# A change to a kernel

A Trainium2 kernel in Tile. Each change is traced through the code before it is run; then its result is given, and at the end why.

## The inputs

From the reference program:

~~~python
D_MODEL = 1024
BATCH = 1
SEQ = 1024
DEPTH = 1
HEAD_DIM = 64
N_Q_HEADS = 8
N_KV_HEADS = 2
Q_REP = N_Q_HEADS // N_KV_HEADS
ATTN_WIDTH = N_Q_HEADS * HEAD_DIM
KV_WIDTH = N_KV_HEADS * HEAD_DIM
WINDOW = 128
ATTN_BLOCK = 128
N_GMLP_GROUPS = 8
GMLP_WIDTH = D_MODEL - ATTN_WIDTH
GMLP_GROUP_DIM = GMLP_WIDTH // N_GMLP_GROUPS
CHUNK = 128
MIX_WIDTH = ATTN_WIDTH + GMLP_WIDTH
IN_WIDTH = ATTN_WIDTH + 2 * KV_WIDTH + 2 * GMLP_WIDTH
N_EXPERTS = 32
TOP_K = 4
D_FF = D_MODEL
SWIGLU_LIMIT = 7.0
SWIGLU_ALPHA = 1.702
MOE_BLOCK = 128
LN_EPS = 1e-5
DEEPNORM_ALPHA = (2.0 * DEPTH) ** 0.25
DEEPNORM_BETA = (8.0 * DEPTH) ** -0.25
NEG_INF = -1e30
kernel_name = "hybrid_swa_sink_gmlp_moe_deepnorm"
~~~

The reference program's inputs, by name, type and shape:

~~~text
x: float32 [1, 1024, 1024]
w_in: float32 [1, 1024, 1792]
b_in: float32 [1, 1792]
sinks: float32 [1, 8]
ln_v_g: float32 [1, 512]
ln_v_b: float32 [1, 512]
w_spatial: float32 [1, 8, 128, 128]
b_spatial: float32 [1, 8, 128]
w_out: float32 [1, 1024, 1024]
b_out: float32 [1, 1024]
ln1_g: float32 [1, 1024]
ln1_b: float32 [1, 1024]
w_router: float32 [1, 1024, 32]
b_router: float32 [1, 32]
w_gate: float32 [1, 32, 1024, 1024]
b_gate: float32 [1, 32, 1024]
w_up: float32 [1, 32, 1024, 1024]
b_up: float32 [1, 32, 1024]
w_down: float32 [1, 32, 1024, 1024]
b_down: float32 [1, 32, 1024]
ln2_g: float32 [1, 1024]
ln2_b: float32 [1, 1024]
~~~

## The kernel

This version passes the check below. Parts that the changes do not touch are left out, as marked.

~~~python
import math
from contextlib import ExitStack
import concourse.bass as bass
import concourse.tile as tile
from concourse import mybir
from concourse._compat import with_exitstack
F32 = mybir.dt.float32
F32R = mybir.dt.float32r
F16 = mybir.dt.float16
I32 = mybir.dt.int32
AF = mybir.ActivationFunctionType
OP = mybir.AluOpType
AX = mybir.AxisListType
PSUM = bass.MemoryType.PSUM
DRAM = bass.MemoryType.DRAM
S, D, NB = 1024, 1024, 8
# ... lines 17 to 21 left out
NE = 32
# ... lines 23 to 25 left out
CAP = [256, 244, 216, 204, 192, 186, 180, 172, 164, 160, 154, 150, 148, 144, 140, 136,
# ... lines 27 to 42 left out
CAP = [CAP[r] for r in ORDER]
NFL = NE * 12
def whole(m):
    return (m + 15) // 16 * 16
class Layer:
    def __init__(self, tc, ctx, a):
        self.tc, self.nc, self.a = tc, tc.nc, a
        self.base = ctx.enter_context(tc.tile_pool(name="base", bufs=1))
        self.dram = ctx.enter_context(tc.tile_pool(name="dram", bufs=1, space=DRAM))
    def consts(self):
# ... lines 53 to 78 left out
        nc.gpsimd.tensor_scalar(self.dummy[:, 1:2], self.dummy[:, 0:1], -1.0, None, op0=OP.mult)
# ... lines 80 to 114 left out
    def mixer(self):
# ... lines 116 to 123 left out
        with ExitStack() as right:
            def pool(n):
                return right.enter_context(tc.tile_pool(name=n, bufs=1, side="right"))
            self.pl = pool("pl")
            with ExitStack() as main:
                self.px, self.pwt = (main.enter_context(tc.tile_pool(name=n, bufs=1, side="right")) for n in ("px", "pwt"))
                raw = ExitStack()
                self.prw = raw.enter_context(tc.tile_pool(name="prw", bufs=1, side="right"))
                self.project(raw)
        self.pb = self.left.enter_context(tc.tile_pool(name="pb", bufs=1))
# ... lines 134 to 137 left out
    def project(self, raw):
        tc, nc, a = self.tc, self.nc, self.a
        px, pl, pwt, prw, ps = self.px, self.pl, self.pwt, self.prw, self.ps
# ... lines 141 to 151 left out
        def split_w(n):
            t = RW.pop(n)
# ... lines 154 to 160 left out
            W.setdefault(units[n][0], []).append((wh, wl))
# ... lines 162 to 170 left out
        def t_mm(i):
            h = seq[i][0]
            (wh, wl), = W.pop(i)
            pt = ps.tile([128, 512], F32, name="psp", bufs=2)
# ... lines 175 to 179 left out
        def t_out(i, pt):
# ... lines 181 to 183 left out
            if pc[0] == "q":
                nc.scalar.activation(self.q[:, c, hs], pt, AF.Identity, bias=self.bT[:, c:c + 1])
            elif pc == "k":
                for z in range(2):
                    zs = slice(64 * z, 64 * z + 64)
                    nc.vector.tensor_scalar(self.kbd[zs, z, hs], pt[zs], self.bT[zs, c:c + 1], None, op0=OP.add)
            elif pc == "v":
                vt = pl.tile([128, 4, 128], F32, name="vt", bufs=1)
                nc.scalar.activation(vt.rearrange("p a b -> p (a b)"), pt, AF.Identity, bias=self.bT[:, c:c + 1])
                def back():
                    pv = ps.tile([128, 4, 128], F32, name="pst", bufs=2)
                    for t in range(4):
                        nc.tensor.transpose(pv[:, t], vt[:, t], self.iden)
                    nc.vector.tensor_copy(self.v[:, 4 * h:4 * h + 4], pv)
                slots.setdefault(i + 1, []).append(back)
            else:
                nc.scalar.activation(self.u[:, c - 6, hs], pt, AF.Gelu_apprx_tanh, bias=self.bT[:, c:c + 1])
        def m_block(i, t, w):
            h, pc = seq[i]
            b, n = 4 * h + t, int(pc[1])
            pm = ps.tile([128, 512], F32, name="psp", bufs=2)
            ts = slice(128 * t, 128 * t + 128)
            for k in range(8):
                wh, wl = w[k // 4]
                nc.tensor.matmul(pm[:, :256], xh[h, k][:, ts], wh[:, k % 4], start=(k == 0), stop=False)
                nc.tensor.matmul(pm[:, :256], xl[h, k][:, ts], wh[:, k % 4], start=False, stop=False)
                nc.tensor.matmul(pm[:, :256], xh[h, k][:, ts], wl[:, k % 4], start=False, stop=(k == 7))
            g = self.g[:, b, 256 * n:256 * n + 256]
            nc.vector.tensor_add(g, pm[:, :256], self.bvg[:, 256 * n:256 * n + 256])
# ... lines 213 to 216 left out
        def ln1(b):
# ... lines 218 to 221 left out
            nc.vector.tensor_reduce(st[:, 0], g, axis=AX.X, op=OP.add)
            nc.vector.tensor_scalar(st[:, 1], st[:, 0], 1.0 / 64, None, op0=OP.mult)
            nc.vector.tensor_sub(g, g, bc(st[:, 1]))
            nc.scalar.activation(sq, g, AF.Square)
        def ln2(b):
            g, st, sq = LN[b]
            nc.vector.tensor_reduce(st[:, 2], sq, axis=AX.X, op=OP.add)
            nc.vector.tensor_scalar(st[:, 2], st[:, 2], 1.0 / 64, EPS, op0=OP.mult, op1=OP.add)
            nc.gpsimd.tensor_tensor(st[:, 3], st[:, 2], self.mhalf, op=OP.pow)
        def ln3(b):
            g, st, sq = LN.pop(b)
# ... lines 233 to 236 left out
        slots = {}
        def later(i, f, *x):
            slots.setdefault(i, []).append(lambda: f(*x))
# ... lines 240 to 272 left out
        for i, (h, pc) in enumerate(seq):
# ... lines 274 to 279 left out
            else:
                w = W.pop(i)
# ... lines 282 to 299 left out
            for f in slots.pop(i, []):
# ... lines 301 to 319 left out
    def stages(self):
        nc, a, p, ps = self.nc, self.a, self.pk, self.ps
# ... lines 322 to 331 left out
        def scores_mm(b, c):
            k0 = max(b - 1, 0) * 128
            nk = 256 if b else 128
            pp = PS[b, c] = ps.tile([128, 2, 256], F32, name="psc", bufs=2)
            nc.tensor.matmul(pp[:, :, :nk], self.q[:, c, 128 * b:128 * b + 128], self.kbd[:, :, k0:k0 + nk],
                             start=True, stop=True)
        def scores_max(b, c):
# ... lines 339 to 344 left out
            s, st, pp = P[b], ST[b], PS.pop((b, c))
            for z in range(2):
                i = 2 * c + z
                nc.vector.tensor_tensor_reduce(out=s[:, c, z, :nk], in0=pp[:, z, :nk], in1=m0, scale=0.125,
                                               scalar=self.sink[:, i:i + 1], op0=OP.add, op1=OP.max,
                                               accum_out=st[:, 0, i:i + 1])
        def exps(b):
            nk = 256 if b else 128
            s, st = P[b], ST[b]
            nc.vector.tensor_scalar(st[:, 1], st[:, 0], -1.0, None, op0=OP.mult)
            nc.vector.tensor_add(st[:, 2], self.sink, st[:, 1])
            for i in range(8):
                nc.scalar.activation(s[:, i // 2, i % 2, :nk], s[:, i // 2, i % 2, :nk], AF.Exp, bias=st[:, 1, i:i + 1],
                                     accum_out=st[:, 3, i:i + 1])
            nc.scalar.activation(st[:, 2], st[:, 2], AF.Exp)
        def weigh(b):
            nk = 256 if b else 128
            s, st = P[b], ST.pop(b)
            nc.vector.tensor_add(st[:, 4], st[:, 3], st[:, 2])
            nc.vector.reciprocal(st[:, 4], st[:, 4])
            for i in range(8):
                nc.vector.tensor_scalar(s[:, i // 2, i % 2, :nk], s[:, i // 2, i % 2, :nk], st[:, 4, i:i + 1], None,
                                        op0=OP.mult)
        def turn(b):
            s = P.pop(b)
            for i, kb in blocks(b):
                for z in range(2):
                    pp = ps.tile([128, 4, 128], F32, name="pst", bufs=2)
# ... lines 373 to 375 left out
                    nc.scalar.copy(t, pp)
# ... lines 377 to 380 left out
        def attend_mm(b):
            mh, ml = mixed(b)
            po = PS[b] = ps.tile([128, 4, 128], F32, name="pso", bufs=2)
            n = len(blocks(b))
            for i, kb in blocks(b):
                for z in range(2):
                    nc.tensor.matmul(po[64 * z:64 * z + 64], self.v[:, kb, 64 * z:64 * z + 64], PT.pop((b, i, z)),
                                     start=(i == 0), stop=(i == n - 1))
            nc.scalar.copy(mh[:, 0:4], po)
        def attend_ml(b):
            mh, ml = MX[b]
            nc.vector.tensor_sub(ml[:, 0:4], PS.pop(b), mh[:, 0:4].bitcast(F32))
        def gate(b):
            mh, ml = mixed(b)
            pg = ps.tile([128, 4, 128], F32, name="pso", bufs=2)
# ... lines 396 to 404 left out
        def gate_cp(b):
            mh, ml = mixed(b)
            sg = PS.pop((b, "g"))
            nc.scalar.copy(mh[:, 4:8], sg)
            nc.vector.tensor_sub(ml[:, 4:8], sg, mh[:, 4:8].bitcast(F32))
        for f in (scores_mm, scores_max, exps, gate_cp, weigh, turn, attend_mm, attend_ml, gate):
            setattr(self, f.__name__, f)
    def start_out(self):
        tc, nc, a = self.tc, self.nc, self.a
        pt = self.pt = self.left.enter_context(tc.tile_pool(name="pt", bufs=1))
# ... lines 415 to 424 left out
    def weights(self):
# ... lines 426 to 428 left out
        def wo_split(m):
            w = self.wo[m]
            n, cs = m // 4, slice(128 * (m % 4), 128 * (m % 4) + 128)
            nc.scalar.activation(woh[n][:, :, cs], w, AF.Copy)
            nc.vector.tensor_sub(wol[n][:, :, cs], w, woh[n][:, :, cs].bitcast(F32))
            if m < 3:
                self.wo.append(self.wo_piece(m + 5))
# ... lines 436 to 442 left out
    def blocks(self):
        nc, a = self.nc, self.a
        pb, pt, ps = self.pb, self.pt, self.ps
# ... lines 446 to 448 left out
        l1g = self.row(pb, "ln1_g", D)
        l1b = self.row(pb, "ln1_b", D)
# ... lines 451 to 453 left out
        H, PO, HT, PL, TK, P3, HI = {}, {}, {}, {}, {}, {}, {}
# ... lines 455 to 458 left out
        def out_mm(b, n, ks=(4, 5, 6, 7, 0, 1, 2, 3)):
            mh, ml = MX[b]
            if 4 in ks:
                PO[b, n] = ps.tile([128, 512], F32, name="psp", bufs=2)
# ... lines 463 to 467 left out
        def out_add(b, n):
            x = XB[b]
            cs = slice(512 * n, 512 * n + 512)
            nc.vector.tensor_add(x[:, cs], PO.pop((b, n)), x[:, cs])
            if n == 0:
                HT[b] = pb.tile([128, 2, 6], F32, name="bn", bufs=2), pb.tile([128, 4], F32, name="mv", bufs=2)
            nc.vector.bn_stats(HT[b][0][:, n], x[:, cs])
            if n:
                self.scale1(*HT[b])
# ... lines 477 to 491 stand in the diff
                if b == NB - 2:
                    nc.vector.tensor_mul(x, x, l1g)
                nc.vector.tensor_add(x, x, l1b)
# ... lines 495 to 502 stand in the diff
        def norm3a(b):
            hi = HI[b] = pt.tile([128, 2, D], F16, name="t4k", bufs=3)
            nc.scalar.activation(hi[:, 0], XB[b], AF.Copy, scale=HS)
        def norm3b(b, keep=True):
            h, hi = XB[b], HI.pop(b)
            nc.vector.scalar_tensor_tensor(hi[:, 1], h, HS, hi[:, 0], op0=OP.mult, op1=OP.subtract,
                                           accum_out=self.FH[:, b:b + 1])
            nc.sync.dma_start(self.htab[128 * b:128 * b + 128], hi.rearrange("p a d -> p (a d)"))
            if keep:
                keep_h(b)
        def keep_h(b):
            h = XB[b]
            rows = slice(128 * b, 128 * b + 128)
            nc.sync.dma_start(self.h32[rows], h)
            ha = pt.tile([128, D], F32, name="t4k", bufs=3)
            if b < NB - 2:
                nc.gpsimd.tensor_scalar(ha, h, ALPHA, None, op0=OP.mult)
            else:
                nc.scalar.mul(ha, h, ALPHA)
            nc.sync.dma_start(self.acc[rows], ha)
        def route1(b, ns=(0, 1)):
# ... lines 524 to 527 left out
            for n in ns:
                pp = ps.tile([128, 4, 128], F32, name="psc", bufs=2)
# ... lines 530 to 532 left out
                nc.scalar.copy(hT[:, 4 * n:4 * n + 4], pp)
        def route2(b):
            hT = H.pop(b)
            pp = PL[b] = ps.tile([128, 512], F32, name="pst", bufs=2)
# ... lines 537 to 547 left out
        def route3a(b):
            p2 = ps.tile([128, 512], F32, name="psc", bufs=2)
            nc.tensor.matmul(p2[:, :32], PL.pop(b), self.i4, start=True, stop=True)
# ... lines 551 to 555 left out
            nc.gpsimd.tensor_scalar(gt[:, 32:33], t8[:, 0:1], -1.0, None, op0=OP.mult)
            TK[b] = gt, t8, lg
        def route3b(b):
            gt, t8, lg = TK[b]
            nc.scalar.activation(gt[:, 0:32], lg, AF.Exp, bias=gt[:, 32:33])
            nc.scalar.activation(gt[:, 36:40], t8[:, 0:4], AF.Exp, bias=gt[:, 32:33], accum_out=gt[:, 33:34])
# ... lines 562 to 571 left out
        def route4a(b):
            mk = self.M[:, b]
            p3 = P3[b] = ps.tile([128, 512], F32, name="pst", bufs=2)
# ... lines 575 to 579 left out
        def route4p(b):
# ... lines 581 to 583 left out
            nc.vector.scalar_tensor_tensor(sk[:, 0:32], P3.pop(b)[:, :32], 1.0, self.M[:, b], op0=OP.add, op1=OP.mult)
        def route4g(b):
# ... lines 586 to 588 left out
            nc.vector.scalar_tensor_tensor(gt[:, 0:32], gt[:, 0:32], gt[:, 34:35], self.M[:, b], op0=OP.mult, op1=OP.mult)
            nc.vector.tensor_copy(sk[:, 32:64], gt[:, 0:32])
            nc.vector.tensor_sub(gt[:, 0:32], gt[:, 0:32], sk[:, 32:64])
            nc.vector.tensor_scalar(sk[:, 64:96], gt[:, 0:32], G2S, None, op0=OP.mult)
        def early_p(b):
            sk = TK[b][1]
            nc.vector.tensor_tensor(self.prod[:, 0], sk[:, None, 0:32].to_broadcast([128, 2, NE]), self.SR, op=OP.mult)
            nc.vector.tensor_reduce(self.PE[:, b], self.prod[:, 0], axis=AX.X, op=OP.max)
        def route5(b):
            p4 = ps.tile([128, 1024], F16, name="pst", bufs=2)
            nc.tensor.transpose(p4[:96, :128], TK.pop(b), self.iden16)
# ... lines 600 to 606 left out
        for b in range(NB - 1):
# ... lines 608 to 612 left out
            do(norm1, b - 1)
# ... lines 614 to 667 left out
        norm1(b - 1)
# ... lines 669 to 676 left out
        self.places(0, b - 2)
        out_mm(b, 1, (0, 1, 2, 3))
        route1(b - 1)
        self.out.close()
        self.open_more()
        self.loads()
# ... lines 683 to 694 stand in the diff
        norm3a(b)
# ... lines 696 to 709 stand in the diff
        self.places(b - 1, b)
        self.hi(0, 1)
        route4p(b)
        early_p(b)
        self.places(b, b + 1)
        self.rows()
        self.lo(0, 0)
# ... lines 717 to 723 stand in the diff
        for i in (b - 2, b - 1, b):
            route5(i)
        self.loads()
    def open_raw(self):
        p = self.praw = self.held.enter_context(self.tc.tile_pool(name="praw", bufs=1, side="right"))
# ... lines 729 to 739 left out
        self.FL = p.tile([128, NFL], F32, name="FL")
# ... lines 741 to 744 left out
        pv = self.ps.tile([128, 512], F32, name="pst", bufs=2)
        for j in range(2):
            nc.tensor.matmul(pv[:, NE * j:NE * j + NE], self.sel[:32, 0, j:j + 1].to_broadcast([32, 128]), self.iden16[:32, :NE],
                             start=True, stop=True)
        nc.vector.tensor_copy(self.SR, pv[:, :2 * NE].rearrange("p (a e) -> p a e", e=NE))
        self.loads()
    def open_more(self):
# ... lines 752 to 754 left out
        self.XT = [p.tile([128, 2 * D], F16, name=f"xg{i}") for i in range(2)]
        self.nxg = 0
    def choose1(self, b):
        nc = self.nc
        pr = self.pr = self.ps.tile([128, 512], F32, name="pso", bufs=2)
        nc.tensor.matmul(pr[:96, :NE], self.ones16[:, :96], self.cum[:, b], start=True, stop=True)
        for g in range(3):
            nc.tensor.matmul(pr[32 * g:32 * g + 32, 64:65], self.cum[:, b], self.ones16[:, 0:1], start=True, stop=True,
                             tile_position=(0, 32 * g))
    def choose2(self):
        nc, p, pr = self.nc, self.pk, self.pr
# ... lines 766 to 768 left out
        nc.vector.tensor_copy(row, pr[:96, :NE])
        nc.vector.tensor_copy(w[:, 0:1], pr[:96, 64:65])
        nc.vector.scalar_tensor_tensor(eq, row, w[:, 0:1], self.tri, op0=OP.is_equal, op1=OP.mult)
        nc.vector.scalar_tensor_tensor(eq, row, w[:, 0:1], eq, op0=OP.is_gt, op1=OP.add, accum_out=w[:, 1:2])
# ... lines 773 to 778 left out
    def chosen(self):
        nc, p, ps = self.nc, self.base, self.ps
        w, sel = self.chw, self.sel
        pe = ps.tile([128, 512], F32, name="pso", bufs=2)
# ... lines 783 to 785 left out
        nc.vector.scalar_tensor_tensor(w[:32, 2:3], sel[:32, 0, 1:2], -1.0, sel[:32, 0, 0:1], op0=OP.mult, op1=OP.add)
        self.bump = p.tile([32, 3, NE], F16, name="bump")
        for g in range(3):
            nc.vector.tensor_scalar(self.bump[:, g], self.iden[:32, :NE], w[:32, 2:3], 2048.0, op0=OP.mult, op1=OP.mult)
    def ahead(self, b0, b1):
        nc, n = self.nc, b1 - b0
        pv = self.ps.tile([128, 4, 128], F32, name="pso", bufs=2)
        for i in range(n):
            nc.tensor.matmul(pv[:, i // 4, 8 * (i % 4):8 * (i % 4) + 6], self.TS[:, b0 + i],
                             self.sel.rearrange("p a e -> p (a e)"), start=True, stop=True)
        for i in range(0, n, 4):
            m = min(4, n - i)
            v = pv[:, i // 4, :8 * m].rearrange("p (b q) -> p b q", q=8)
# ... lines 799 to 808 left out
    def rows(self):
        nc = self.nc
        ways = []
        for j, o in ((0, 0), (0, 128), (1, 0)):
            ways.append((j, o, min(whole(CAP[j]) - o, 128), self.ps.tile([128, 512], F32, name="pso" if j == 0 else "psc", bufs=2)))
# ... lines 814 to 817 left out
                    nc.tensor.matmul(pt[:m, 0:2], self.iden16[:, :m], self.dum16, start=True, stop=False)
                nc.tensor.matmul(pt[:m, 0:2], self.OHE[:, b, c:c + m], self.V[:, b, 0], start=False, stop=(b == NB - 1))
        for j, o, m, pt in ways:
            t = self.praw.tile([128, 4], F32, name="ixf", bufs=4)
            ix = self.IDX[j, o] = self.praw.tile([128, 1], I32, name="ix", bufs=16)
            nc.vector.tensor_copy(t[:m, 0:2], pt[:m, 0:2])
# ... lines 824 to 830 stand in the diff
            for b in range(NB):
                self.nc.tensor.matmul(pt[:m, 4 * i:4 * i + 4].rearrange("p (a c) -> p a c", c=2), self.OHE[:, b, c:c + m],
                                      self.cols(b, j), start=(b == 0), stop=(b == NB - 1))
        for i, (j, o, m) in enumerate(ways):
            self.weight(j, o, m, pt[:, 4 * i:4 * i + 4])
    def weight(self, j, o, m, src):
        nc, p = self.nc, self.praw
        t = p.tile([128, 4], F32, name="ixf", bufs=4)
        nc.scalar.copy(t[:m, 2:3], src[:m, 2:3])
        gw = self.GW[j, o] = p.tile([128, 1], F32, name="gw", bufs=16)
        nc.scalar.activation(gw[:m], src[:m, 3:4], AF.Identity, scale=1.0 / G2S, bias=t[:m, 2:3])
    def index(self, j, o, m, src):
# ... lines 843 to 845 left out
        nc.scalar.activation(t[:m, 0:1], src[:m, 0:1], AF.Identity, bias=self.dummy[:m, 0:1])
        nc.scalar.activation(ix[:m], src[:m, 1:2], AF.Identity, scale=self.dummy[:m, 1:2], bias=t[:m, 0:1])
    def gather(self, j, o, m, x=None):
        if x is None:
            x = self.XT[self.nxg % 4]
# ... lines 851 to 854 left out
    def hi(self, i, z):
        if z == 0:
            self.W[i] = self.WT[self.nth[i] % 3]
        self.nc.scalar.activation(self.W[i][:, 0, 4 * z:4 * z + 4], self.RAW[i, z], AF.Copy, scale=WS)
    def lo(self, i, z):
        t = self.W[i][:, :, 4 * z:4 * z + 4]
        self.nc.vector.scalar_tensor_tensor(t[:, 1], self.RAW.pop((i, z)), WS, t[:, 0], op0=OP.mult, op1=OP.subtract,
                                            accum_out=self.FL[:, self.nfl:self.nfl + 1])
        self.nfl += 1
    def plan(self):
        pieces, at = self.pieces, self.at = [], {}
# ... lines 866 to 871 stand in the diff
                if t % 2:
                    seq += prev[t // 2:t // 2 + 1]
        s, e = NE - 2, NE - 1
        seq += [("g", s, 0), ("d", s - 2, 0), ("u", s, 0), ("d", s - 2, 1), ("g", s, 1), ("d", s - 1, 0), ("u", s, 1),
                ("d", s - 1, 1), ("g", e, 0), ("d", s, 0), ("d", s, 1), ("u", e, 0), ("g", e, 1), ("u", e, 1), None,
                ("d", e, 0), ("d", e, 1)]
        for pc in seq:
            if pc:
                at[pc] = len(pieces)
            pieces.append(pc or (None, 0, 0))
# ... lines 882 to 888 left out
    def loads(self, most=NFL):
        nc, a, E, BI = self.nc, self.a, self.E, self.BI
        end = len(self.halves)
        while self.summed and end <= self.nld < min(self.nfl + len(self.RW), end + NB // 2):
            v = self.nld - end
            w = self.RW[RING[(self.nld - 4) % 7]].rearrange("p (t a) c -> p t (a c)", t=2)
            nc.sync.dma_start(w, self.acc[256 * v:256 * v + 256].rearrange("(t p) c -> p t c", t=2))
            self.X += [w[:, t] for t in range(2)]
            self.nld += 1
        while self.nld < min(self.nfl + len(self.RW), end, most):
            i, z = self.halves[self.nld]
            kind, j, hf = self.pieces[i]
            if j not in E:
                src = self.early[0:1, j:j + 1] if j < 2 else self.slot_e[0:1, j:j + 1]
                E[j] = nc.sync.value_load(src, min_val=0, max_val=NE - 1)
                BI[j] = self.praw.tile([128, 24], F32, name="bi", bufs=6)
                nc.sync.dma_start(BI[j], a["b_e"][bass.ds(E[j], 1)].rearrange("o p c -> p (o c)"))
            w = self.RAW[i, z] = self.RW[self.nld if self.nld < 4 else RING[(self.nld - 4) % 7]]
            nc.sync.dma_start(w, a["w_" + kind][bass.ds(E[j], 1), hf, :, 4 * z:4 * z + 4].rearrange("o p k c -> p (o k) c"))
            self.nld += 1
    def rank(self):
        nc, p, ps = self.nc, self.pm, self.psm
        self.PP = p.tile([128, NB, NE], F16, name="PP")
        w = p.tile([96, 8], F32, name="rkw")
        row = p.tile([128, NE], F32, name="crow")
# ... lines 914 to 920 stand in the diff
        nc.tensor.matmul(pr[:96, 64:65], self.bump.rearrange("p a e -> p (a e)"), self.ones16[:32, 0:1], start=False, stop=True)
        nc.tensor.matmul(pr[:32, 65:66], tot[:, 0], self.ones16[:, 0:1], start=True, stop=True)
        nc.vector.tensor_copy(row, pr[:, :NE])
        nc.vector.tensor_copy(w[:, 0:1], pr[:96, 64:65])
        eq = p.tile([96, NE], F32, name="eq")
        nc.vector.scalar_tensor_tensor(eq, row[:96], w[:, 0:1], self.tri, op0=OP.is_equal, op1=OP.mult)
        nc.vector.scalar_tensor_tensor(eq, row[:96], w[:, 0:1], eq, op0=OP.is_gt, op1=OP.add,
                                       accum_out=w[:, 1:2])
        perm = p.tile([96, 96], F16, name="perm")
        nc.vector.tensor_scalar(perm, self.ibd, w[:, 1:2], None, op0=OP.is_equal)
# ... lines 931 to 937 stand in the diff
        nc.vector.tensor_copy(self.slot_e, pe[0:1, 0:32])
        self.slot_c = p.tile([1, NE], F32, name="slot_c")
        nc.vector.tensor_copy(self.slot_c, pe[0:1, 32:64])
# ... lines 941 to 947 stand in the diff
            for i in range(2):
                nc.scalar.copy(self.V[:, 4 * g:4 * g + 4, 1:, i], pv[:, :, 32 + 32 * i:64 + 32 * i])
    def moe(self):
        tc, nc, a, pm, ps, pmm = self.tc, self.nc, self.a, self.pw, self.psm, self.pm
        IDX, GW, XG, W = self.IDX, self.GW, self.XG, self.W
        XT, HID, YT = {}, {}, {}
        self.XT += [pm.tile([128, 2 * D], F16, name=f"xg{i}") for i in range(2, 4)]
# ... lines 955 to 960 left out
        def onehot(j):
            n = wide(j)
            oh = OH[j] = pm.tile([128, NB, n], F16, name="oh", bufs=1)
            nc.vector.tensor_tensor(oh, self.iota1[:, None, :n].to_broadcast([128, NB, n]),
                                    self.PP[:, :, j:j + 1].to_broadcast([128, NB, n]), op=OP.is_equal)
        def rows_of(j):
            oh = OH.pop(j)
            pt = ps.tile([128, 512], F32, name="pt", bufs=2)
            for i, (o, m) in enumerate(subs(j)):
                m = whole(m)
                p4 = PT[j, o] = pt[:, 4 * i:4 * i + 4]
                for b in range(NB):
                    nc.tensor.matmul(p4[:m].rearrange("p (a c) -> p a c", c=2), oh[:, b, o:o + m], self.cols(b, j), start=(b == 0), stop=(b == NB - 1))
        def index(j):
            for o, m in subs(j):
                src, m = PT.pop((j, o)), whole(m)
# ... lines 977 to 981 left out
        XP = {}
        def xpose(j, o, m):
            if o == 0:
                XT[j] = pm.tile([128, 2, 8, CAP[j]], F16, name=f"xt{j % 2}", bufs=1)
            x = XG.pop((j, o))
            for z in range(2):
                pt = XP[j, o, z] = ps.tile([128, 8, 128], F16, name="pt", bufs=2)
                for k in range(8):
                    nc.tensor.transpose(pt[:, k, :m], x[:m, z * D + 128 * k:z * D + 128 * k + 128],
# ... lines 991 to 997 stand in the diff
            n = 3 * ks[0]
            for k in range(*ks):
                for wz, xz in ((0, 0), (0, 1), (1, 0)):
                    nc.tensor.matmul(out, w[:, wz, k, 128 * fc:128 * fc + 128], x[:, xz, k], start=(n == 0), stop=(n == 23))
                    n += 1
        def bc(t, c0, nf, n):
            return t[:, c0:c0 + nf, None].to_broadcast([128, nf, n])
        def groups(j):
            nf = 4 if CAP[j] <= 128 and j < NE - 1 else 2
            return [(f, nf) for f in range(0, 4, nf)]
        def multiply(i):
            kind, j, hf = pieces[i]
            n = CAP[j]
            w = W.pop(i)
            x = (HID if kind == "d" else XT)[j]
            for f, nf in groups(j):
                pt = ps.tile([128, 512], F32, name="p" + kind, bufs=2)
                pt = PG[kind, j, hf, f] = pt[:, :nf * n].rearrange("p (f n) -> p f n", n=n)
                if (kind, j, hf) != ("d", NE - 1, 0):
                    for q in range(nf):
                        mm(pt[:, q], w, x, f + q)
            if (kind, j, hf) == ("d", NE - 1, 0):
                for q in range(2):
                    for ks in ((0, 4), (4, 8)):
                        for f, nf in groups(j):
                            mm(PG[kind, j, hf, f][:, q], w, x, f + q, ks)
        GV, UV = {}, {}
        def evac(k, out, src, bi, c, nf, n):
            if k == "g":
                for q in range(nf):
                    nc.scalar.activation(out[:, q], src[:, q], AF.Identity, scale=1.0 / (HS * WS), bias=bi[:, c + q:c + q + 1])
# ... lines 1029 to 1035 stand in the diff
            evac("g", gv, PG.pop(("g", j, hf, f)), BI[j], c, nf, n)
            nc.vector.tensor_scalar(gv, gv, LIMIT, None, op0=OP.min)
        def gate2(j, c):
            nc.scalar.activation(GV[j, c], GV[j, c], AF.Gelu_apprx_sigmoid)
        def glu1(j, hf, f, nf):
            n, c = CAP[j], 4 * hf + f
            if c == 0:
                HID[j] = pm.tile([128, 2, 8, n], F16, name=f"hid{j % 2}", bufs=2)
            uv = UV[j, c] = tmp("uv", n, nf)
            evac("u", uv, PG.pop(("u", j, hf, f)), BI[j], 8 + c, nf, n)
            nc.vector.tensor_scalar(uv, uv, LIMIT, -LIMIT, op0=OP.min, op1=OP.max)
        def glu3(j, c):
            nc.vector.scalar_tensor_tensor(UV[j, c], UV[j, c], 1.0, GV[j, c], op0=OP.add, op1=OP.mult)
        def glu4(j, c, nf):
            nc.scalar.activation(HID[j][:, 0, c:c + nf], UV[j, c], AF.Copy, scale=ZS)
        def glu5(j, c, nf):
            h = HID[j][:, :, c:c + nf]
            nc.vector.scalar_tensor_tensor(h[:, 1], UV[j, c], ZS, h[:, 0], op0=OP.mult, op1=OP.subtract)
        def down(j, hf, f, nf):
            n = CAP[j]
            c = 4 * hf + f
            if c == 0:
                YT[j] = pm.tile([128, 8, wide(j)], F32, name="yt", bufs=1)
                if wide(j) > n:
                    nc.gpsimd.memset(YT[j][:, :, n:], 0.0)
            nc.vector.scalar_tensor_tensor(YT[j][:, c:c + nf, :n], PG.pop(("d", j, hf, f)), 1.0 / (ZS * WS),
                                           bc(BI[j], 16 + c, nf, n), op0=OP.mult, op1=OP.add)
        YP = {}
        def turn(j, o, m):
            m = whole(m)
            for g in range(2):
                pt = YP[j, o, g] = ps.tile([128, 4, 128], F32, name="pt", bufs=2)
                for i in range(4):
                    nc.tensor.transpose(pt[:m, i], YT[j][:, 4 * g + i, o:o + m], self.iden)
        def combine(j, o, m):
            m = whole(m)
            y = pm.tile([128, D], F32, name="y", bufs=2)
            for g in range(2):
                nc.scalar.activation(y[:m, 512 * g:512 * g + 512], YP.pop((j, o, g))[:m].rearrange("p a b -> p (a b)"),
                                     AF.Copy, scale=GW[j, o][:m])
            nc.gpsimd.indirect_dma_start(out=self.acc, out_offset=bass.IndirectOffsetOnAxis(ap=IDX[j, o][:m], axis=0),
                                         in_=y[:m], in_offset=None, compute_op=OP.add)
        TL = NE - 1
        def last1(j):
            m = whole(CAP[j])
            y = self.yl = pm.tile([128, D], F32, name="y", bufs=2)
            for g in range(2):
                cs = slice(512 * g, 512 * g + 512)
                nc.scalar.activation(y[:m, cs], YP.pop((j, 0, g))[:m].rearrange("p a b -> p (a b)"),
                                     AF.Copy, scale=GW[j, 0][:m])
                nc.vector.tensor_add(self.xl[:m, cs], self.xl[:m, cs], y[:m, cs])
        def last2(j):
            m = whole(CAP[j])
            self.sums(self.xl[:m], self.fmv[:m, :, NB], self.junk[:m])
            nc.gpsimd.indirect_dma_start(out=self.acc, out_offset=bass.IndirectOffsetOnAxis(ap=IDX[j, 0][:m], axis=0),
                                         in_=self.yl[:m], in_offset=None, compute_op=OP.add)
        def last3(j):
            m = whole(CAP[j])
            x, mv = self.xl, self.fmv[:, :, NB]
            for g in range(2):
                cs = slice(512 * g, 512 * g + 512)
                nc.vector.scalar_tensor_tensor(x[:m, cs], x[:m, cs], mv[:m, 0:1], self.l2g[:m, cs], op0=OP.add, op1=OP.mult)
                nc.vector.scalar_tensor_tensor(x[:m, cs], x[:m, cs], mv[:m, 2:3], self.l2b[:m, cs], op0=OP.mult, op1=OP.add)
            nc.gpsimd.indirect_dma_start(out=a["out"], out_offset=bass.IndirectOffsetOnAxis(ap=IDX[j, 0][:m], axis=0),
                                         in_=x[:m], in_offset=None)
        n = len(pieces)
        ev = {}
        for j in range(NE):
# ... lines 1104 to 1114 stand in the diff
                for f in (turn, combine):
                    ev.setdefault((at["d", j, 1] + 2 + q, f.__name__), []).append((f, (j, o, m)))
        def run(i, *names):
            for nm in names:
                for f, x in ev.pop((i, nm), []):
                    f(*x)
        rank = self.rank()
        next(rank)
        for i in range(-4, n + 4):
            run(i, "index", "turn", "xpose")
# ... lines 1125 to 1133 stand in the diff
            gr = groups(j)
            sp = [(i + LA, z) for z in range(2)] if 1 < i + LA < n and pieces[i + LA][0] else []
            def each(k, fn, *x):
                if kind == k:
                    for f, nf in gr:
                        fn(*[{"j": j, "hf": hf, "f": f, "nf": nf, "c": 4 * hf + f}[q] for q in x])
            for st in SEQ["last" if (kind, j, hf) == ("u", NE - 1, 1) else kind]:
# ... lines 1141 to 1143 left out
                elif st == "l0" or st == "l1":
                    for x in sp[int(st[1]):int(st[1]) + 1]:
                        lo(*x)
                elif st == "g1":
                    each("g", gate1, "j", "hf", "f", "nf")
                elif st == "g2":
                    each("g", gate2, "j", "c")
                elif st == "u1":
                    each("u", glu1, "j", "hf", "f", "nf")
                elif st == "u3":
                    each("u", glu3, "j", "c")
                elif st == "u4":
                    each("u", glu4, "j", "c", "nf")
                elif st == "u5":
                    each("u", glu5, "j", "c", "nf")
                elif st == "d1":
                    each("d", down, "j", "hf", "f", "nf")
                else:
# ... lines 1162 to 1169 stand in the diff
                self.fmv = pmm.tile([128, 4, NB + 1], F32, name="fmv")
                self.xl, self.junk = (x.bitcast(F32) for x in self.XT[2:])
            if i == n - 5:
                self.summed = True
                m = whole(CAP[TL])
                nc.gpsimd.indirect_dma_start(out=self.xl[:m], out_offset=None, in_=self.acc,
                                             in_offset=bass.IndirectOffsetOnAxis(ap=IDX[TL, 0][:m], axis=0))
            self.loads()
# ... lines 1178 to 1183 left out
        assert not ev
    def sums(self, x, mv, junk):
        nc, m = self.nc, x.shape[0]
        nc.scalar.activation(junk, x, AF.Copy, accum_out=mv[:, 3:4])
        nc.scalar.mul(mv[:, 0:1], mv[:, 3:4], -1.0 / D)
        nc.scalar.activation(junk, x, AF.Square, bias=mv[:, 0:1], accum_out=mv[:, 1:2])
        nc.gpsimd.tensor_scalar(mv[:, 1:2], mv[:, 1:2], 1.0 / D, EPS, op0=OP.mult, op1=OP.add)
        nc.gpsimd.tensor_tensor(mv[:, 2:3], mv[:, 1:2], self.mhalf[:m, 0:1], op=OP.pow)
    def first_norm(self, f, b):
        nc, a = self.nc, self.a
        x, mv = self.X[b], self.fmv[:, :, b]
        if f == "s":
            self.sums(x, mv, self.junk)
        else:
            nc.vector.scalar_tensor_tensor(x, x, mv[:, 0:1], self.l2g, op0=OP.add, op1=OP.mult)
            nc.vector.scalar_tensor_tensor(x, x, mv[:, 2:3], self.l2b, op0=OP.mult, op1=OP.add)
# ... lines 1200 to 1206 stand in the diff
        nc.vector.tensor_reduce(bs, bad, axis=AX.X, op=OP.max)
        pt = self.psm.tile([128, 512], F32, name="pt", bufs=2)
        nc.tensor.matmul(pt[:, 0:1], self.ones16, bs, start=True, stop=True)
        self.ok = pm.tile([128, 1], F32, name="okf")
        nc.vector.tensor_scalar(self.ok, pt[:, 0:1], 0.5, None, op0=OP.is_lt)
        self.flag = pm.tile([1, 4], I32, name="flag")
        most = pm.tile([1, 1], F32, name="most")
        nc.vector.tensor_scalar(self.over[:, NE:], self.ok[0:1], -1.0, 1.0, op0=OP.mult, op1=OP.add)
# ... lines 1215 to 1217 left out
    def rescue(self):
        tc, nc, a, pm = self.tc, self.nc, self.a, self.pm
        flag, ok = self.flag, self.ok
        some = nc.values_load(flag[0:1, 0:1], min_val=0, max_val=S)
        with tc.If(some > 0):
            with tc.tile_pool(name="rq", bufs=1) as p, tc.tile_pool(name="psq2", bufs=1, space=PSUM) as ps:
# ... lines 1224 to 1227 left out
                nc.vector.tensor_scalar(first, first, ok, None, op0=OP.mult)
# ... lines 1229 to 1243 left out
                with tc.If(allr > 0):
                    for b in range(NB):
                        x = p.tile([128, D], F32, name="x", bufs=2)
                        nc.sync.dma_start(x, self.h32[128 * b:128 * b + 128])
                        nc.vector.tensor_scalar(x, x, ALPHA, None, op0=OP.mult)
                        nc.sync.dma_start(self.acc[128 * b:128 * b + 128], x)
                nk = nc.values_load(which[0:1, 0:1], min_val=0, max_val=NE * NB)
                with tc.For_i(0, nk, 1):
                    nc.vector.tensor_scalar(step, nb, cur[:, 0:1], None, op0=OP.is_le)
                    nc.vector.tensor_reduce(cur[:, 1:2], step, axis=AX.X, op=OP.add)
                    nc.vector.tensor_copy(which[:, 1:2], cur[:, 1:2])
                    nc.vector.tensor_scalar(cur[:, 0:1], cur[:, 0:1], 1.0, None, op0=OP.add)
                    j = nc.values_load(which[0:1, 1:2], min_val=0, max_val=NE - 1)
                    self.block(p, ps, j, first[:, bass.ds(j, 1)])
                self.norm_rows(*(p.tile([128, D], F32, name=n) for n in ("l2g", "l2b")))
                with tc.tile_pool(name="pf", bufs=1) as self.pf:
                    self.final()
    def block(self, p, ps, j, past):
# ... lines 1262 to 1267 left out
        at = p.tile([128, 1], F32, name="at")
# ... lines 1269 to 1273 left out
        nc.vector.tensor_scalar(io, self.iota1[:, :128], at, None, op0=OP.add)
        nc.vector.tensor_scalar(past, at, 128.0, None, op0=OP.add)
        oh = p.tile([128, NB, 128], F16, name="oh")
        for b in range(NB):
            nc.vector.tensor_scalar(oh[:, b], io, pj[:, b:b + 1], None, op0=OP.is_equal)
        pt = ps.tile([128, 512], F32, name="pa", bufs=1)
        for b in range(NB):
            nc.tensor.matmul(pt[:, :4], oh[:, b], vj[:, b], start=(b == 0), stop=(b == NB - 1))
# ... lines 1282 to 1284 left out
        nc.vector.scalar_tensor_tensor(t[:, 0:1], t[:, 1:2], self.dummy[:, 1:2], t[:, 0:1], op0=OP.mult, op1=OP.add)
        nc.vector.tensor_scalar(ix, t[:, 0:1], self.dummy[:, 0:1], None, op0=OP.add)
        gw = p.tile([128, 1], F32, name="gw")
        nc.vector.scalar_tensor_tensor(gw, t[:, 3:4], 1.0 / G2S, t[:, 2:3], op0=OP.mult, op1=OP.add)
# ... lines 1289 to 1291 left out
        def turn(src, name):
            dst = p.tile([128, NB, 128], F32, name=name)
            for g in range(2):
                pp = ps.tile([128, 4, 128], F32, name="pb", bufs=2)
# ... lines 1296 to 1299 left out
        def product(kind, hf, rhs, name):
            w = p.tile([128, 8, 512], F32, name="w", bufs=2)
            nc.sync.dma_start(w, a["w_" + kind][bass.ds(e, 1), hf].rearrange("o p k c -> p (o k) c"))
            pp = ps.tile([128, 4, 128], F32, name=name, bufs=1)
# ... lines 1304 to 1311 left out
        for hf in range(2):
            pg = product("g", hf, xT, "pg")
            pu = product("u", hf, xT, "pu")
            gv = p.tile([128, 4, 128], F32, name="gv")
            uv = p.tile([128, 4, 128], F32, name="uv")
            nc.vector.tensor_add(gv, pg, bc(4 * hf))
            nc.vector.tensor_scalar(gv, gv, LIMIT, None, op0=OP.min)
            nc.scalar.activation(gv, gv, AF.Gelu_apprx_sigmoid)
            nc.vector.tensor_add(uv, pu, bc(8 + 4 * hf))
            nc.vector.tensor_scalar(uv, uv, LIMIT, -LIMIT, op0=OP.min, op1=OP.max)
            nc.vector.scalar_tensor_tensor(hid[:, 4 * hf:4 * hf + 4], uv, 1.0, gv, op0=OP.add, op1=OP.mult)
        yt = p.tile([128, 8, 128], F32, name="yt")
        for hf in range(2):
            py = product("d", hf, hid, "pg")
            nc.vector.tensor_add(yt[:, 4 * hf:4 * hf + 4], py, bc(16 + 4 * hf))
        y = turn(lambda i: yt[:, i], "yr")
        nc.vector.tensor_scalar(y, y, gw, None, op0=OP.mult)
        nc.gpsimd.indirect_dma_start(out=self.acc, out_offset=bass.IndirectOffsetOnAxis(ap=ix, axis=0),
                                     in_=y.rearrange("p a b -> p (a b)"), in_offset=None, compute_op=OP.add)
# ... lines 1331 to 1335 left out
    def final(self):
# ... lines 1337 to 1339 left out
        mv = p.tile([128, 4, NB], F32, name="mv")
        def col(k, b):
            return mv[:, k, b:b + 1]
        def stats(b):
            for n in range(2):
                nc.vector.bn_stats(st[:, b, n], x[b][:, 512 * n:512 * n + 512])
            nc.vector.bn_aggr(mv[:, 0:2, b], st[:, b])
            nc.vector.tensor_scalar(col(1, b), col(1, b), EPS, None, op0=OP.add)
            nc.gpsimd.tensor_tensor(col(2, b), col(1, b), self.mhalf[:, 0:1], op=OP.pow)
        def scale(b):
            if b in self.BY_DVE:
                nc.vector.scalar_tensor_tensor(x[b], x[b], col(0, b), self.l2g, op0=OP.subtract, op1=OP.mult)
                nc.vector.scalar_tensor_tensor(x[b], x[b], col(2, b), self.l2b, op0=OP.mult, op1=OP.add)
            else:
                nc.vector.tensor_scalar(col(3, b), col(0, b), col(2, b), -1.0, op0=OP.mult, op1=OP.mult)
                nc.scalar.activation(x[b], x[b], AF.Identity, scale=col(2, b), bias=col(3, b))
# ... lines 1356 to 1358 left out
        def add(b):
# ... lines 1360 to 1364 left out
        for i in range(NB + 3):
            for f, d in ((stats, 0), (scale, 1), (mul, 2), (add, 3)):
                if 0 <= i - d < NB:
                    f(i - d)
    def scale1(self, st, mv):
        nc = self.nc
        nc.vector.bn_aggr(mv[:, 0:2], st)
        nc.vector.tensor_scalar(mv[:, 1:2], mv[:, 1:2], EPS, None, op0=OP.add)
        nc.gpsimd.tensor_tensor(mv[:, 2:3], mv[:, 1:2], self.mhalf[:, 0:1], op=OP.pow)
    def scale2(self, mv):
        self.nc.vector.tensor_scalar(mv[:, 3:4], mv[:, 0:1], mv[:, 2:3], -1.0, op0=OP.mult, op1=OP.mult)
    def run(self):
        tc = self.tc
        with tc.manual_schedule():
# ... lines 1379 to 1381 left out
            self.keep = self.held.enter_context(tc.tile_pool(name="keep", bufs=1, side="right"))
            with ExitStack() as self.left:
                self.pk = self.left.enter_context(tc.tile_pool(name="pk", bufs=1))
                self.ps = self.left.enter_context(tc.tile_pool(name="psx", bufs=1, space=PSUM))
                self.mixer()
            with tc.tile_pool(name="pm", bufs=1) as self.pm:
                with tc.tile_pool(name="pw", bufs=1) as self.pw, tc.tile_pool(name="psm", bufs=1, space=PSUM) as self.psm:
# ... lines 1389 to 1394 left out
def lay(x, w_in, b_in, sinks, ln_v_g, ln_v_b, w_spatial, b_spatial, w_out, b_out, ln1_g, ln1_b, w_router, b_router, w_gate, b_gate,
# ... lines 1396 to 1420 left out
    bias = np.stack([b_gate[0], b_up[0], b_down[0]], 1).reshape(NE, 24, 128)
    d["b_e"] = c(bias.transpose(0, 2, 1))
    slots = np.full((3, 32, 3, NE), -1.0, np.float32)
# ... lines 1424 to 1441 left out
~~~

## The check

Each version is built for the chip and then run in the instruction-level simulator with its race detector on. The run must end, and the outputs must be finite and agree with the reference within bounds. A version can fail by a data race, a semaphore race, a deadlock, NaN or inf, wrong values, a read of memory that it has not written, or a refusal by the build. The simulator fills memory that was never written with NaN and refuses most reads of bytes that still belong to an earlier tile. Tile gives a tile its slot at its first write; tiles of one tag take their slots in the order in which the code first writes them, while other ready work may be reordered; a deadlock over slots is found when the kernel is built.

## Change 1, to the kernel above

~~~diff
--- before.py
+++ after.py
@@ -477,15 +477,16 @@
         def norm1(b):
             x = XB[b]
             st, mv = HT.pop(b)
-            self.scale2(mv)
             if b < NB - 1:
+                self.scale2(mv)
                 nc.scalar.activation(x, x, AF.Identity, scale=mv[:, 2:3], bias=mv[:, 3:4])
                 if b < NB - 2:
                     nc.gpsimd.tensor_mul(x, x, l1g)
                 return
             for n in range(2):
                 cs = slice(512 * n, 512 * n + 512)
-                nc.scalar.activation(x[:, cs], x[:, cs], AF.Identity, scale=mv[:, 2:3], bias=mv[:, 3:4])
+                nc.vector.scalar_tensor_tensor(x[:, cs], x[:, cs], mv[:, 0:1], l1g[:, cs], op0=OP.subtract, op1=OP.mult)
+            HT[b] = mv
         def norm2(b):
             x = XB[b]
             if b < NB - 1:
@@ -495,8 +496,7 @@
                 return
             for n in range(2):
                 cs = slice(512 * n, 512 * n + 512)
-                nc.vector.tensor_mul(x[:, cs], x[:, cs], l1g[:, cs])
-                nc.vector.tensor_add(x[:, cs], x[:, cs], l1b[:, cs])
+                nc.vector.scalar_tensor_tensor(x[:, cs], x[:, cs], HT[b][:, 2:3], l1b[:, cs], op0=OP.mult, op1=OP.add)
         def norm3(b):
             norm3a(b)
             norm3b(b)
@@ -683,12 +683,12 @@
         out_add(b, 1)
         norm3a(b - 1)
         route2(b - 1)
+        norm1(b)
         route2b(b - 1)
-        norm1(b)
-        norm3b(b - 1, False)
         route4a(b - 2)
         route3a(b - 1)
         norm2(b)
+        norm3b(b - 1, False)
         route1(b, (0,))
         route4p(b - 2)
         early_p(b - 2)
@@ -696,14 +696,15 @@
         route1(b, (1,))
         route3b(b - 1)
         keep_h(b - 1)
+        norm3b(b, False)
         self.hi(0, 0)
         self.places(b - 2, b - 1)
         route4a(b - 1)
         route2(b)
         route2b(b)
-        norm3b(b, False)
         route3a(b)
         route3b(b)
+        keep_h(b)
         route4p(b - 1)
         early_p(b - 1)
         route4a(b)
@@ -717,7 +718,6 @@
         self.hi(1, 0)
         self.lo(0, 1)
         self.loads()
-        keep_h(b)
         self.hi(1, 1)
         for i in (b - 2, b - 1, b):
             route4g(i)
@@ -824,7 +824,7 @@
             nc.vector.scalar_tensor_tensor(ix[:m], t[:m, 1:2], self.dummy[:m, 1:2], t[:m, 0:1], op0=OP.mult, op1=OP.add)
             self.gather(j, o, m, self.WT[2][:, 0, :4].rearrange("p k c -> p (k c)") if o else None)
     def weights_of(self):
-        pt = self.psm.tile([128, 512], F32, name="pt", bufs=2)
+        pt = self.psm.tile([128, 512], F32, name="pd", bufs=2)
         ways = [(j, o, min(whole(CAP[j]) - o, 128)) for j, o in ((0, 0), (0, 128), (1, 0))]
         for i, (j, o, m) in enumerate(ways):
             c = j * whole(CAP[0]) + o
@@ -866,6 +866,8 @@
         seq = []
         for s in range(0, NE - 2, 2):
             own = [(k, j, hf) for hf in range(2) for j in (s, s + 1) for k in "gu"]
+            if s == 0:
+                own[1:3] = own[2:0:-1]
             prev = [("d", j, hf) for j in (s - 2, s - 1) for hf in range(2)] if s else []
             for t, pc in enumerate(own):
                 seq.append(pc)
@@ -914,7 +916,7 @@
         tot = p.tile([128, 3, NE], F16, name="tot")
         nc.vector.tensor_copy(tot, self.cum[:, NB:NB + 1].to_broadcast([128, 3, NE]))
         yield
-        pr = ps.tile([128, 512], F32, name="pt", bufs=2)
+        pr = ps.tile([128, 512], F32, name="pd", bufs=2)
         nc.tensor.matmul(pr[:, :NE], self.ones16, tot[:, 0], start=True, stop=False)
         nc.tensor.matmul(pr[:, :NE], self.ones16[:32], self.bump[:, 0], start=False, stop=True)
         nc.tensor.matmul(pr[:96, 64:65], tot.rearrange("p a e -> p (a e)"), self.ones16[:, 0:1], start=True, stop=False)
@@ -931,7 +933,7 @@
         cnt = p.tile([32, 1], F16, name="cnt")
         nc.vector.tensor_copy(cnt, pr[:32, 65:66])
         yield
-        pe = ps.tile([128, 512], F32, name="pt", bufs=2)
+        pe = ps.tile([128, 512], F32, name="pd", bufs=2)
         nc.tensor.matmul(pe[0:1, 0:32], self.ecol, perm[0:32, 0:32], start=True, stop=True)
         nc.tensor.matmul(pe[0:1, 32:64], cnt, perm[0:32, 0:32], start=True, stop=True)
         self.slot_e = p.tile([1, NE], I32, name="slot_e")
@@ -941,7 +943,7 @@
         self.over = p.tile([1, NE + 1], F32, name="over")
         nc.gpsimd.tensor_sub(self.over[:, 0:NE], self.slot_c, self.first)
         for g in range(2):
-            pv = ps.tile([128, 4, 128], F32, name="pt", bufs=2)
+            pv = ps.tile([128, 4, 128], F32, name="pd", bufs=2)
             for i in range(4):
                 nc.tensor.matmul(pv[:, i, :96], self.TS[:, 4 * g + i], perm, start=True, stop=True)
             nc.vector.tensor_copy(self.PP[:, 4 * g:4 * g + 4], pv[:, :, 0:32])
@@ -991,7 +993,7 @@
                                         self.iden16[:m, :m])
         def xcopy(j, o, m):
             for z in range(2):
-                nc.scalar.copy(XT[j][:, z, :, o:o + m], XP.pop((j, o, z))[:, :, :m])
+                (nc.vector.tensor_copy if j == 0 and z else nc.scalar.copy)(XT[j][:, z, :, o:o + m], XP.pop((j, o, z))[:, :, :m])
         pieces, at, BI, hi, lo = self.pieces, self.at, self.BI, self.hi, self.lo
         OH, PT, PG = {}, {}, {}
         def mm(out, w, x, fc, ks=(0, 8)):
@@ -1029,7 +1031,7 @@
             else:
                 nc.vector.scalar_tensor_tensor(out, src, 1.0 / (HS * WS), bc(bi, c, nf, n), op0=OP.mult, op1=OP.add)
         def tmp(nm, n, nf):
-            return pm.tile([128, 512], F32, name=nm, bufs=2)[:, :nf * n].rearrange("p (f n) -> p f n", n=n)
+            return pm.tile([128, 512], F32, name=nm, bufs=3 if nm == "gv" else 2)[:, :nf * n].rearrange("p (f n) -> p f n", n=n)
         def gate1(j, hf, f, nf):
             n, c = CAP[j], 4 * hf + f
             gv = GV[j, c] = tmp("gv", n, nf)
@@ -1104,11 +1106,11 @@
             t = at["g", j, 0]
             t0 = 3 * j - 5
             for k, (f, d) in enumerate(((onehot, 11), (rows_of, 10), (index, 9), (gather, 8)) if j > 1 else ()):
-                i = j - 1 + k // 2 if j < 4 else max(t - d, t0 + k)
+                i = j - 2 + k // 2 if j < 4 else max(t - d, t0 + k)
                 ev.setdefault((i, f.__name__), []).append((f, (j,)))
             for q, (o, m) in enumerate(subs(j)):
                 for f in (xpose, xcopy):
-                    ev.setdefault((max(t - 3 + q, q - 2 if j == 0 else 1), f.__name__), []).append((f, (j, o, m)))
+                    ev.setdefault((max(t - 3 + q + (j == 2), q - 2 if j == 0 else 0), f.__name__), []).append((f, (j, o, m)))
                 if j == TL:
                     ev.setdefault((at["d", j, 1] + 2, "turn"), []).append((turn, (j, o, m)))
                     continue
@@ -1125,9 +1127,10 @@
             if i == -4:
                 next(rank)
             if i == -1:
-                for z in range(2):
-                    lo(1, z)
-                    self.loads()
+                lo(1, 0)
+                next(rank, None)
+                lo(1, 1)
+                self.loads()
             if i == 4:
                 self.weights_of()
             kind, j, hf = pieces[i - 1] if 0 < i <= n else (None, 0, 0)
@@ -1162,8 +1165,6 @@
                     run(i, st)
             if 0 <= i < n and pieces[i][0]:
                 multiply(i)
-            if i == 0:
-                next(rank, None)
             run(i, "rows_of")
             if i == n - 7:
                 self.norm_rows(*(x.bitcast(F32) for x in self.XT[:2]))
@@ -1200,7 +1201,7 @@
             nc.sync.dma_start(a["out"][128 * b:128 * b + 128], x)
     def flags(self, pm):
         nc = self.nc
-        bad = pm.tile([128, NFL + NB], F32, name="bad")
+        bad = self.pw.tile([128, NFL + NB], F32, name="oh", bufs=1)
         nc.vector.tensor_scalar(bad[:, :NFL], self.FL, 0.0, 0.0, op0=OP.mult, op1=OP.not_equal)
         nc.vector.tensor_scalar(bad[:, NFL:], self.FH, 0.0, 0.0, op0=OP.mult, op1=OP.not_equal)
         bs = pm.tile([128, 1], F16, name="bads")
~~~

### Trace

1. The diff in order.
 - norm1/norm2: block NB-1 normalises on VectorE in two steps; `HT[b] = mv` carries tag "mv".
 - Tail of blocks(): norm1(b), norm3b(b-1), norm3b(b) and keep_h(b) move; tag "t4k" (3 slots).
 - weights_of and rank's `pr`, `pe`, `pv`: PSUM tag "pt" becomes "pd".
 - plan: pieces 1 and 2 swap.
 - xcopy: j=0, z=1 goes to VectorE.
 - tmp: "gv" has 3 slots.
 - Events: j=2,3 helpers one step earlier, xpose/xcopy of j=2 one later, j=1 floor 0.
 - rank's last part moves from the end of i=0 to i=-1; one loads() replaces two.
 - flags: `bad` moves to pool pw, tag "oh".

2. norm1 for b=7. The new form is `(x - mv0) * l1g`, then `x * HT[b][:, 2:3] + l1b`. That equals (x-mean)·rstd·g+b, with mv0 from `bn_aggr` and mv2 from the GpSimd pow in scale1. Column 3 is no longer written, and neither printed line reads it for b=7. norm1 pops the tuple first and stores only mv; the early `return` keeps blocks 0 to 6 out of that store. All operands are SBUF F32 with a [P,1] scalar, legal on VectorE. mv was allocated in out_add(7,1) and no later block takes tag "mv", so its slot survives to norm2.

3. Does the moved norm3b find its data? The new order is norm3a(6), route2(6), norm1(7), ..., norm2(7), norm3b(6), route1(7,(0,)), ..., norm3a(7), route1(7,(1,)), route3b(6), keep_h(6), norm3b(7). `HI.pop(7)` follows norm3a(7), which writes `hi[:, 0]` after norm2(7). VectorE's wait on ScalarE's write is a tracked tile dependency. It closes.

4. Tag "t4k", 3 slots of 4096 bytes: H(6), hi(6), H(7), hi(7), ha(6), ha(7), in that order both before and after. ha(7) can take the slot of H(7), which route2(7) reads last, ahead of keep_h(7), and ha(6) can take that of hi(6). Its last reader is the htab DMA in norm3b(6), issued before keep_h(6) and keep_h(7), and the VectorE work before that DMA needs nothing from keep_h(7). No cycle. keep_h(7) uses `nc.scalar.mul` and reads XB[7], which nothing printed rewrites after norm2. The moved functions take no PSUM, so the psc/pst/pso order is unchanged.

5. PSUM tags in psm: pt, pg, pu, pd at two banks each make 8. "pd" tiles in write order: pr (i=-4), pe, pv0, pv1 (i=-1), weights_of (i=4), then the first down product. Piece positions: 0 to 7 are the s=0 block, then g2 8, u2 9, d0 10. pv0 needs pr free; its last reader `tensor_copy(cnt, pr[:32, 65:66])` stands before the second yield. pv1 needs pe free; `slot_c` is its last reader and precedes pv1. weights_of needs pv0 free, whose copies are issued at i=-1. d0 at i=10 needs pv1 and the weights_of tile free; both are read long before. No slot waits on a later instruction.

6. Does rank have exactly two yields? The printed body shows one after `tot` and one after `cnt`. The call before the loop reaches the first, i=-4 the second, and i=-1 finishes. PE's pe matmul at i=-1 sits behind xpose(0,128), whose pt slots need both xcopy(0,0) copies. The z=1 copy is now on VectorE at i=-2, ahead of rank's VectorE copies at i=-1. No cycle.

7. Plan order by hand: own = g00,u00,g10,u10,... `own[2:0:-1]` is [g10,u00], giving g00,g10,u00,u10,g01,u01,g11,u11. So at["g",1,0]=1. xpose/xcopy of j=1 fall at max(-2,0)=0. rows() gathers only (1,0) for j=1, so there is one sub. At i=0 xcopy runs in the stage loop before multiply(0), and multiply(1) reads XT[1] a step later. The stage list for kind None already ran xcopy at -2 and -1 for j=0.

8. Does loading piece 1 as g1 need an unwritten expert id? The first four halves are now g0 and g1, so `self.early[0:1, 1:2]` is read sooner. Its writer is in lines left out. The selection `sel` covers both j together, and a tracked read of a tile waits for whatever wrote it earlier. Nothing printed contradicts this. slot_e is first needed at half 16, while nfl at i=-1 is 4 and the RW ring cannot reach that far. Merging the loads() calls only delays them; the loop issues both halves.

9. PSUM pg and gv with g0 then g1. CAP[0] > 128 gives two pg tiles at i=0. At i=1 gate1 evacuates both before multiply(1) takes one for j=1 (nf=4, since CAP[1] ≤ 128). gv: gate1(0) takes two slots at i=1 and gate1(1) a third at i=2. glu3 for expert 0 comes only at i=3, so two slots would have blocked VectorE or ScalarE ahead of the release. With `bufs=3` the third is free. g01 at i=5 reuses the slots released at i=3. uv is still consumed within its own u step.

10. Earlier helpers: onehot(2) and rows_of(2) at i=0, index(2) and gather(2) at 1, then 3 one step later. PP and V are written at i=-1, ahead of them. "pt": xpose(1) takes both banks at i=0, xcopy frees them in the stage loop, and rows_of(2) comes after multiply. index(2) opens i=1, before rows_of(3). One item stays open: onehot at i=0 has kind None, and SEQ is left out, so whether its None entry names "onehot" cannot be checked.

11. j=2 transposes: at 8-3+1=6 and 7. xt0's old tile is last read by u01, piece 5, so xcopy at 6 follows it, and g2 at 8 reads after 7. Gathered rows go to XT[2] on, while experts 0 and 1 were transposed by i=0. gather(4) at 12 follows xpose(2) and xpose(3) at 8 and 9.

12. xcopy on VectorE reads F16 PSUM, which the Trainium skill's PSUM page allows for any dtype, and writes SBUF. z=0 and z=1 are different banks, so ScalarE and VectorE do not meet in one bank.

13. flags: `self.pw` opens on the same line as `self.psm`, which flags already uses, so it is live. `bad` is 392·4=1568 bytes; "oh" tiles are 16·n bytes, and both parts of `bad` are written before the reduce. Space: gv adds 2048 bytes and `bad` leaves pm, a net of about 480; the total cannot be formed.

14. Weighing: no fault is certain. The riskiest new access is PE's and VectorE's use of three live gv tiles with g0,g1 ahead of u0, closed by `bufs=3 if nm == "gv"`. The remaining doubt is the unseen SEQ None entry and the SBUF total. The forecast is a pass.

Verdict before the run: it passes the check (chance of passing: 85 in 100).

### Result

The version passed the check. It also gave the right result on a Trainium2 chip.

## Why change 1 passed

A near version deadlocked:

~~~text
DeadlockException: Deadlock detected!
Tile gv_3898 (needed by I-3899, InstActivation from kernel.py::1028) is waiting for a slot of tag 'gv' (without tag= or offset=, a tile's tag is its name) of pool 'pw' (bufs=2); all of that tag's slots are held by gv_3742, gv_3746.
Tile pu_4043 (needed by I-4044, InstMatmult from kernel.py::1001) is waiting for a slot of tag 'pu' (without tag= or offset=, a tile's tag is its name) of pool 'psm' (bufs=2); all of that tag's slots are held by pu_3915, pu_3964.
If the tiles on a line above must be live at the same time, raise bufs= for their tag or give some of them another tag.
  line 1437, in kernel: with tile.TileContext(nc) as tc:
~~~

From that version to this one:

~~~diff
--- before.py
+++ after.py
@@ -866,5 +866,7 @@
         seq = []
         for s in range(0, NE - 2, 2):
-            own = [(k, j, hf) for hf in range(2) for k in "gu" for j in (s, s + 1)]
+            own = [(k, j, hf) for hf in range(2) for j in (s, s + 1) for k in "gu"]
+            if s == 0:
+                own[1:3] = own[2:0:-1]
             prev = [("d", j, hf) for j in (s - 2, s - 1) for hf in range(2)] if s else []
             for t, pc in enumerate(own):
@@ -1030,5 +1032,5 @@
                 nc.vector.scalar_tensor_tensor(out, src, 1.0 / (HS * WS), bc(bi, c, nf, n), op0=OP.mult, op1=OP.add)
         def tmp(nm, n, nf):
-            return pm.tile([128, 512], F32, name=nm, bufs=2)[:, :nf * n].rearrange("p (f n) -> p f n", n=n)
+            return pm.tile([128, 512], F32, name=nm, bufs=3 if nm == "gv" else 2)[:, :nf * n].rearrange("p (f n) -> p f n", n=n)
         def gate1(j, hf, f, nf):
             n, c = CAP[j], 4 * hf + f
@@ -1109,5 +1111,5 @@
             for q, (o, m) in enumerate(subs(j)):
                 for f in (xpose, xcopy):
-                    ev.setdefault((max(t - 3 + q, q - 2 if j == 0 else 1), f.__name__), []).append((f, (j, o, m)))
+                    ev.setdefault((max(t - 3 + q + (j == 2), q - 2 if j == 0 else 0), f.__name__), []).append((f, (j, o, m)))
                 if j == TL:
                     ev.setdefault((at["d", j, 1] + 2, "turn"), []).append((turn, (j, o, m)))
@@ -1200,5 +1202,5 @@
     def flags(self, pm):
         nc = self.nc
-        bad = pm.tile([128, NFL + NB], F32, name="bad")
+        bad = self.pw.tile([128, NFL + NB], F32, name="oh", bufs=1)
         nc.vector.tensor_scalar(bad[:, :NFL], self.FL, 0.0, 0.0, op0=OP.mult, op1=OP.not_equal)
         nc.vector.tensor_scalar(bad[:, NFL:], self.FH, 0.0, 0.0, op0=OP.mult, op1=OP.not_equal)
~~~

The easiest place to break was the new piece order: with `own[1:3] = own[2:0:-1]` expert 1's first g piece comes before expert 0's u piece. `rows` treats expert 0 as two row blocks and expert 1 as one, so `groups` gives expert 0 two "gv" tiles and expert 1 one. `glu3` is the last reader of a "gv" tile. Expert 0's `glu3` runs only at i=3, so at i=2 three tiles are live. `bufs=3 if nm == "gv"` covers exactly that. Later pieces put no other g between a g and its own u (for the last two experts only d pieces come between), so they hold at most two.

The near version put `for k in "gu"` outside `for j in (s, s + 1)` in every block and kept two slots. Its message has an `InstActivation` waiting for tag 'gv' with both slots held; likely this is `evac` for the second expert's g. VectorE's `tensor_scalar(gv, gv, LIMIT, ...)` waits for that activation. It stands ahead of the `glu1` and `glu3` work that would free "pu" and "gv", so the 'pu' line is likely a consequence. The rule is in the message: tiles of a tag that must be live together need that many slots.

The trace in hindsight. The forecast was right, and step 9 decided it with the correct cause. One statement is loosely worded and one is false. Step 2: "mv was allocated in out_add(7,1)" holds for the slot, which is given at the first write, in `scale1` with n=1; the `tile` call itself stands under `if n == 0` and is made in out_add(7,0). Step 14 is false in "PE's and VectorE's use of three live gv tiles"; `evac` writes gv on ScalarE and PE never touches it. The other counts hold on recount: d0 at 10, gather(4) at 12, `bad` 1568 bytes, net growth 480. Steps 8, 10 and 13 rested on left-out lines (writer of `early`, length of `RW`, `SEQ`, the space total); the pass settles them for this build.

To carry over. When a piece order is changed so that a producer runs ahead of the consumer that frees its tiles, count the live tiles per tag, using each expert's group count, and compare with `bufs`.
